# A change to a kernel

A Trainium2 kernel in raw Bass. Each change is traced through the code before it is run; then its result is given, and at the end why.

## The inputs

From the reference program:

~~~python
D_MODEL = 1024
BATCH = 1
SEQ = 256
DEPTH = 2
N_A_LAYERS = DEPTH // 2
N_B_LAYERS = DEPTH - N_A_LAYERS
HGRN_HEADS = 8
HGRN_DK = D_MODEL // HGRN_HEADS
HGRN_DV = D_MODEL // HGRN_HEADS
HGRN_CHUNK = 64
DIFF_HEADS = 8
DIFF_DH = D_MODEL // (2 * DIFF_HEADS)
DIFF_DV = 2 * DIFF_DH
Q_BLOCK = 128
N_EXPERTS = 16
N_GROUPS = 4
EXPERTS_PER_GROUP = N_EXPERTS // N_GROUPS
TOP_K = 2
D_EXPERT = 512
MOE_BLOCK = 128
DEEPNORM_ALPHA = (2.0 * DEPTH) ** 0.25
DEEPNORM_BETA = (8.0 * DEPTH) ** -0.25
LN_EPS = 1e-5
RMS_EPS = 1e-6
kernel_name = "yoco_hgrn2_diffattn_grouped_moe"
_drawn_inputs = setup_inputs
def setup_inputs(seed: int = 0) -> dict:
    key = jax.random.key(seed)
    ks = jax.random.split(key, 20)
    D = D_MODEL
    nrm = jax.random.normal
    f32 = jnp.float32
    d_a = HGRN_HEADS * HGRN_DK
    d_bq = 2 * DIFF_HEADS * DIFF_DH
    d_bv = DIFF_HEADS * DIFF_DV
    return {
        "x": nrm(ks[0], (BATCH, SEQ, D), f32),
        "a_w_in": nrm(ks[1], (N_A_LAYERS, D, 4 * d_a), f32) * D ** -0.5,
        "a_lb": nrm(ks[2], (N_A_LAYERS + 1, d_a), f32) * 0.1,
        "a_norm_g": 1.0 + 0.02 * nrm(ks[3], (N_A_LAYERS, HGRN_HEADS, HGRN_DV), f32),
        "a_w_out": nrm(ks[4], (N_A_LAYERS, d_a, D), f32) * d_a ** -0.5 * DEEPNORM_BETA,
        "kv_w": nrm(ks[5], (D, d_bq + d_bv), f32) * D ** -0.5,
        "b_w_q": nrm(ks[6], (N_B_LAYERS, D, d_bq), f32) * D ** -0.5,
        "b_lam": nrm(ks[7], (N_B_LAYERS, 4, DIFF_DH), f32) * 0.1,
        "b_subln_g": 1.0 + 0.02 * nrm(ks[8], (N_B_LAYERS, DIFF_DV), f32),
        "b_w_out": nrm(ks[9], (N_B_LAYERS, d_bv, D), f32) * d_bv ** -0.5 * DEEPNORM_BETA,
        "ln1_g": 1.0 + 0.02 * nrm(ks[10], (DEPTH, D), f32),
        "ln1_b": 0.02 * nrm(ks[11], (DEPTH, D), f32),
        "ln2_g": 1.0 + 0.02 * nrm(ks[12], (DEPTH, D), f32),
        "ln2_b": 0.02 * nrm(ks[13], (DEPTH, D), f32),
        "router_w": nrm(ks[14], (D, N_EXPERTS), f32) * D ** -0.5,
        "router_b": 0.01 * nrm(ks[15], (N_EXPERTS,), f32),
        "moe_w_gate": nrm(ks[16], (DEPTH, N_EXPERTS, D, D_EXPERT), f32) * D ** -0.5,
        "moe_w_up": nrm(ks[17], (DEPTH, N_EXPERTS, D, D_EXPERT), f32) * D ** -0.5,
        "moe_w_down": nrm(ks[18], (DEPTH, N_EXPERTS, D_EXPERT, D), f32) * D_EXPERT ** -0.5 * DEEPNORM_BETA,
    }
def setup_inputs(seed=0):
    import zlib
    import numpy as np
    out = dict(_drawn_inputs(seed))
    spreads = {}
    factors = {'a_norm_g': 4.729, 'b_subln_g': 5.101}
    for name, (base, spread) in spreads.items():
        noise = np.random.default_rng([zlib.crc32(name.encode()), seed]).standard_normal(out[name].shape)
        drawn = base * np.exp(spread * noise) if base else spread * noise
        out[name] = __import__('jax').numpy.asarray(drawn.astype(out[name].dtype))
    for name, factor in factors.items():
        out[name] = (out[name] * factor).astype(out[name].dtype)
    return out
~~~

## The kernel

This version passes the check below. Parts that the changes do not touch are left out, as marked.

~~~python
import itertools
import math
from contextlib import ExitStack
import concourse.bass as bass
from concourse import mybir
F32 = mybir.dt.float32
F32R = mybir.dt.float32r
BF16 = mybir.dt.bfloat16
I32 = mybir.dt.int32
ALU = mybir.AluOpType
ACT = mybir.ActivationFunctionType
AX = mybir.AxisListType
P = 128
D = 1024
T = 256
TT = T // P
KT = D // P
LAYERS = 2
HEADS = 8
CHUNK = 64
DH = 64
E = 16
GROUPS = 4
F = 512
FT = F // P
SLOTS = 64
PAIRS = E // 2
COLS = 512
CHUNK_SIZE = KT // 2 * COLS
SHARE = 32
ALPHA = (2.0 * LAYERS) ** 0.25
LAMBDA_INIT = 0.8 - 0.6 * math.exp(-0.3 * 1)
LN_EPS = 1e-5
RMS_EPS = 1e-6
BIG = 1e30
TINY = 1e-37
SCALE = DH ** -0.5
SMALL = 8 * 16
ROUTER = 7 * 16
LOG_EXP = "natural_log_exp_and_others"
(F0, F1, V0, V1, Q0, Q1, G0, G1, AO0, AO1, K0, BQ0, K1, BQ1, BV0, BV1, BO0, BO1) = range(18)
COLUMNS = (F0, F1, Q0, Q1, K0, BQ0, K1, BQ1)
PIECES = ([(n, part) for n in range(F0, G1 + 1) for part in range(2)]
          + [(AO0, 0), (AO1, 0), (AO0, 1), (AO1, 1)]
          + [(n, part) for n in range(K0, BV1 + 1) for part in range(2)]
          + [(BO0, 0), (BO1, 0), (BO0, 1), (BO1, 1)])
A_PIECES = PIECES.index((K0, 0))
HALF_K = KT // 2
RING = 12
# ... lines 50 to 56 stand in the diff
GATE, UP, DOWN = range(3)
BANK_A, BANK_B, BANK_C, BANK_D = 4, 5, 6, 7
TURN_BANKS = (BANK_C, BANK_D, 0, 1)
def chunk_of(matrix, part, e):
    return 4 * matrix + 2 * part + e
def piece_slot(i):
    return i % RING
def chunk_slot(layer, c):
    return (FIRST_CHUNK[layer] + c) % RING
def build(nc, ins, out):
    ctx = ExitStack()
    with ctx:
        def sb(name, shape, dt=F32):
            return ctx.enter_context(nc.sbuf_tensor(name, shape, dt))
        def sem(name):
            return ctx.enter_context(nc.semaphore(name))
        with nc.sbuf_tensor("ring_lo0", [P, RING // 2, HALF_K, COLS], F32R) as ring_lo0, \
                nc.sbuf_tensor("ring_lo1", [P, RING // 2, HALF_K, COLS], F32R) as ring_lo1, \
# ... lines 75 to 80 stand in the diff
        last_place = weights[:, RING + SPARE, :, :]
# ... lines 82 to 88 stand in the diff
        x = sb("x_sb", [P, TT, D])
        with nc.sbuf_tensor("x_lo", [P, KT, T], F32R) as x_lo:
            pass
        xT = sb("xT", [P, KT, T])
        ident = sb("ident", [P, P])
        causal = sb("causal", [P, P], I32)
        later = sb("later", [P, P], BF16)
        ones16 = sb("ones16", [P, P], BF16)
# ... lines 97 to 116 stand in the diff
        router_bias = sb("router_bias", [P, E])
        stats = sb("stats", [P, TT, 2, 6])
        mv = sb("mv", [P, TT, 2])
        rs = sb("rs", [P, 5, 2 * HEADS])
        ss = sb("ss", [P, 2 * HEADS])
        def at(place, *shape, parts=P, home=scratch):
            size = math.prod(shape)
            assert 0 <= place and place + size <= 54 * K
            ap = home[0:parts, place:place + size]
            names = "abc"[:len(shape)]
            if len(shape) == 1:
                return ap
            return ap.rearrange(f"p ({' '.join(names)}) -> p {' '.join(names)}", **dict(zip(names, shape)))
        v = last_place.rearrange("p k n -> p (k n)").rearrange("p (t n) -> p t n", t=TT)
        hb, hd, hk, hf = (at(8 * K * i, 4, 2 * T) for i in range(4))
        e2 = at(32 * K, 2, 2 * T)
        scm = at(36 * K, 2, 2 * T)
        o3 = at(40 * K, 3, D)
        o = o3[:, 0:TT, :]
        third = o3[:, 2, :].rearrange("p (a h n) -> p a h n", a=4, h=2)
        kbT, state = third[:, 0], third[:, 1]
        junk = at(52 * K, 2 * T)
        elast = sb("elast", [P, 4, 2, 2])
        iota_i = e2[:, 0, 0:T].bitcast(I32)
        ln2_gb = at(0, 2, D)
        g = at(8 * K, TT, D)
        y_hi = at(16 * K, KT, T, home=rounded)
        y_lo = at(24 * K, KT, T, home=rounded)
        kT = at(16 * K, KT, T)
        qT = at(24 * K, KT, T)
        s_ex = at(32 * K, 2, 2, 3 * P)
        TURNED = 6
        aT = [at(8 * K + 3 * P * i, 3, P) for i in range(TURNED - 1)] + [at(38 * K, 3, P)]
        amx = sb("amx", [P, 2, 4])
        asum = sb("asum", [P, HEADS, TT, 2])
        arec = sb("arec", [P, 2, TT, 2])
        floor = sb("floor", [P, TT, HEADS])
        rt = sb("rt", [P, 8, TT * E])
        fold = sb("fold", [P, E])
        rg = sb("rg", [P, 11, TT * E])
        round_e, round_c = (rg[0:1, row, 0:ROUNDS].bitcast(I32) for row in (2, 3))
        expert_f, before_f = rg[0:1, 4, 0:ROUNDS], rg[0:1, 5, 0:ROUNDS]
        versus = sb("versus", [P, TT * GROUPS, 4, 4])
        ended = versus[0:1, :, :, :].rearrange("p g a b -> p (g a b)").rearrange("p (r e) -> p r e", r=ROUNDS)
        slot = sb("slot", [P, TT, E])
        gate = sb("gate", [P, TT, E])
        slot_of = sb("slot_of", [P, TT, 4 * (PAIRS + 1)])
        gate_of = sb("gate_of", [P, TT, 4 * PAIRS])
        second_f = rg[:, 6, 0:PAIRS]
        second = sb("second", [1, PAIRS], I32)
# ... lines 167 to 174 stand in the diff
            ap = at(place[0], *shape, parts=parts, home=home)
# ... lines 176 to 184 stand in the diff
        hT = carve(FT, 2 * SLOTS)
# ... lines 186 to 205 stand in the diff
        x_in = [sem(f"x_in{half}") for half in range(2)]
        zeros_ready = sem("zeros_ready")
        w_first_in = sem("w_first_in")
        w_first = sem("w_first")
        small_in = sem("small_in")
        router_in = sem("router_in")
        ln_in = sem("ln_in")
        arrive = [sem(f"arrive{s}") for s in range(RING)]
        spare_in = [sem(f"spare_in{s}") for s in range(TWICE)]
        hi_ready = sem("hi_ready")
        lo_ready = sem("lo_ready")
        half_done = sem("half_done")
        proj_ready = sem("proj_ready")
        x_hi_ready = sem("x_hi_ready")
        x_hi_dve = sem("x_hi_dve")
        x_lo_ready = sem("x_lo_ready")
        out_sem = sem("out_sem")
        consts_ready = sem("consts_ready")
        pool_step = sem("pool_step")
        dve_step = sem("dve_step")
        act_step = sem("act_step")
        pcol_ready = sem("pcol_ready")
        lam_exp_ready = sem("lam_exp_ready")
        lam_sum_ready = sem("lam_sum_ready")
        tp_ready = sem("tp_ready")
        xT_act = sem("xT_act")
        xT_dve = sem("xT_dve")
        v_act = sem("v_act")
        v_dve = sem("v_dve")
        sg_ready = sem("sg_ready")
# ... lines 236 to 342 left out
        def by_k(ap):
            return ap.rearrange("p (k n) -> p k n", k=HALF_K)
        def from_rows(ap):
            return ap.rearrange("p (n k) -> p k n", k=HALF_K)
# ... lines 347 to 349 left out
        for i, n in enumerate((V0, V1, BV0, BV1)):
            taken[n, 0], taken[n, 1] = (v_act, i + 1), (v_dve, i + 1)
        for i, n in enumerate((Q0, Q1)):
            taken[n, 0], taken[n, 1] = (q_used, 2 * i + 1), (q_used, 2 * i + 2)
        for i, n in enumerate((G0, G1)):
            taken[n, 0], taken[n, 1] = (g_ready, 2 * i + 1), (g_ready, 2 * i + 2)
        for i, n in enumerate((K0, BQ0, K1, BQ1)):
            taken[n, 0], taken[n, 1] = (kq_act, i + 1), (kq_dve, i + 1)
        def ln_col(i, bias, k):
            layer, which = divmod(i, 2)
            if which == 0:
                return ln1_col[:, bias, layer, k:k + 1]
            col = 25 + (2 * bias + layer) * KT + k
            return pcol[:, col:col + 1]
        def loads_before(slot_, piece, layers):
            count = sum(piece_slot(i) == slot_ for i in range(piece))
            for layer in range(layers):
                count += sum((PAIRS // 2 if c < TWICE else PAIRS) for c in range(CHUNKS) if chunk_slot(layer, c) == slot_)
            return count
        def piece_arrival(i):
            slot_ = piece_slot(i)
            return arrive[slot_], 16 * (loads_before(slot_, i, int(i >= A_PIECES)) + 1)
        def chunk_arrival(layer, two, odd, c):
            if c < TWICE and odd:
                return spare_in[c], 16 * two + 16 * (PAIRS // 2 * layer + 1)
            slot_ = chunk_slot(layer, c)
            before = 16 * (loads_before(slot_, FIRST_CHUNK[layer], layer) + 1)
            return arrive[slot_], 16 * two + before if c < TWICE else 32 * two + 16 * odd + before
        def chunk_place(layer, odd, c):
            if c < TWICE and odd:
# ... lines 380 to 389 stand in the diff
            return (proj_ready, 2 * n + 2) if part else (half_done, n + 1)
        def chunk_read(number, matrix, part):
            if matrix == DOWN:
                return (yd_ps if part else down_half), number
            return (up_ps if matrix == UP else gate_ps), 2 * number - 1 + part
        GATHERS = PAIRS + 1
        def gathered(layer, two, odd):
            return GATHERS * layer + 2 * two + (3 if odd else 1)
        def picked(layer, two, odd):
            return (PAIRS // 2 + 1) * layer + two + (2 if odd else 1)
        def of_pair(ap, i):
            return ap.rearrange("p t (e i) -> p t e i", e=2)[:, :, :, i]
        def columns_of(odd):
            return slice(0, 2 * SLOTS) if odd else slice(2 * SLOTS, 4 * SLOTS)
        block = ctx.enter_context(nc.Block())
        @block.sync
        def _(sp):
            w_in, kv = ins["a_w_in"][0], ins["kv_w"]
            w_q, a_out, b_out = ins["b_w_q"][0], ins["a_w_out"][0], ins["b_w_out"][0]
            source = {F0: (w_in, D), F1: (w_in, D + COLS), V0: (w_in, 2 * D), V1: (w_in, 2 * D + COLS),
                      Q0: (w_in, 0), Q1: (w_in, COLS), G0: (w_in, 3 * D), G1: (w_in, 3 * D + COLS),
                      AO0: (a_out, 0), AO1: (a_out, COLS), K0: (kv, 0), K1: (kv, COLS), BQ0: (w_q, 0),
                      BQ1: (w_q, COLS), BV0: (kv, D), BV1: (kv, D + COLS), BO0: (b_out, 0), BO1: (b_out, COLS)}
            experts = (ins["moe_w_gate"], ins["moe_w_up"], ins["moe_w_down"])
            ROWS = HALF_K * P
            def load_piece(i):
                n, part = PIECES[i]
                w, first = source[n]
                w = w[part * ROWS:(part + 1) * ROWS, first:first + COLS].rearrange("(k p) n -> p k n", p=P)
                if i == 0:
# ... lines 420 to 423 left out
            def load_chunk(layer, index, odd, matrix, part, e):
                c = chunk_of(matrix, part, e)
                arrived = spare_in[c] if c < TWICE and odd else arrive[chunk_slot(layer, c)]
                w = experts[matrix]
                rows = w.shape[2] // 2
                w = w[layer, bass.ds(index + PAIRS * e, 1), part * rows:(part + 1) * rows, :]
                sp.dma_start(chunk_place(layer, odd, c).rearrange("p k n -> p (k n)"),
                             w.rearrange("one (p k) n -> p (one k n)", p=P)).then_inc(arrived, 16)
# ... lines 432 to 449 left out
            def load_small():
                sp.dma_start(prow[0:16, :], ins["a_lb"].rearrange("l (h d) -> (l h) d", d=P)).then_inc(small_in, 16)
                sp.dma_start(prow[16:24, :], ins["a_norm_g"][0]).then_inc(small_in, 16)
                sp.dma_start(prow[24:25, :], ins["b_subln_g"]).then_inc(small_in, 16)
                for i, name in enumerate(("ln2_g", "ln2_b")):
                    first = 25 + 2 * KT * i
                    sp.dma_start(prow[first:first + 2 * KT, :], ins[name].rearrange("l (k d) -> (l k) d", d=P)
                                 ).then_inc(small_in, 16)
                for i, name in enumerate(("ln1_g", "ln1_b")):
                    first = 25 + 4 * KT + 2 * KT * i
                    sp.dma_start(prow[first:first + 2 * KT, :], ins[name].rearrange("l (k d) -> (l k) d", d=P)
                                 ).then_inc(small_in, 16)
                sp.dma_start(lam_in[:, :, :].rearrange("p a d -> p (a d)"),
                             ins["b_lam"].rearrange("l a d -> l (a d)").broadcast_to([P, 4 * DH])).then_inc(small_in, 16)
            def load_router():
                for a in range(2):
                    half = slice(a * COLS, (a + 1) * COLS)
                    ks = slice(a * HALF_K, (a + 1) * HALF_K)
                    sp.dma_start(router[:, ks, :], ins["router_w"][half, :].rearrange("(k p) e -> p k e", p=P)
                                 ).then_inc(router_in, 16)
                    for j, name in enumerate(("ln1_g", "ln1_b")):
                        sp.dma_start(ln1_col[:, j, :, ks], ins[name][:, half].rearrange("l (p k) -> p l k", p=P)
                                     ).then_inc(router_in, 16)
                sp.dma_start(router_bias[:, :], ins["router_b"].rearrange("(a e) -> a e", a=1).broadcast_to([P, E])
                             ).then_inc(router_in, 16)
            for i in range(A_PIECES):
                if i < 2:
                    cols = slice(i * COLS, (i + 1) * COLS)
                    sp.dma_start(x[:, :, cols], ins["x"][0, :, cols].rearrange("(t p) n -> p t n", p=P)).then_inc(x_in[i], 16)
                if i >= RING:
                    sp.wait_ge(*multiplied(i - RING))
                load_piece(i)
                if i == 4:
                    load_small()
                if i == 8:
                    load_router()
            def load_part(layer, index, odd, matrix, part, es, pairs):
                sp.wait_ge(*chunk_read(PAIRS * layer + pairs, matrix, part))
                for e in es:
                    load_chunk(layer, index, odd, matrix, part, e)
            def load_step(layer, p, odd, order):
                for matrix, part, es in order:
                    if chunk_of(matrix, part, es[0]) < TWICE:
                        load_part(layer, p + 1, 1 - odd, matrix, part, es, p)
                    else:
# ... lines 495 to 502 stand in the diff
                for c in range(CHUNKS):
                    matrix, rest = divmod(c, 4)
                    part, e = divmod(rest, 2)
                    sp.wait_ge(*multiplied(last - RING + c))
                    load_chunk(layer, 0, 0, matrix, part, e)
                    if c == 7:
                        load_chunk(layer, 1, 1, GATE, 1, 1)
                    if c == 8:
                        if layer:
                            sp.wait_ge(x_affine, 2)
                        load_chunk(layer, 1, 1, UP, 0, 0)
                    if c > 8:
# ... lines 515 to 520 stand in the diff
                for p in range(1, PAIRS):
                    if p == 1:
                        load_step(layer, p, p % 2, NEXT_GATES[0:1])
# ... lines 524 to 538 stand in the diff
                        row = ins[name][layer:layer + 1, :]
                        sp.dma_start(ln2_gb[:, j, :], row.broadcast_to([P, D])).then_inc(ln_in, 16)
                if layer == 0:
                    for i in range(A_PIECES, len(PIECES)):
                        c = i - A_PIECES
                        matrix, rest = divmod(c, 4)
                        if c < CHUNKS:
                            sp.wait_ge(*chunk_read(PAIRS - (c < TWICE), matrix, rest // 2))
                        else:
# ... lines 548 to 553 stand in the diff
                else:
                    sp.wait_ge(*chunk_read(PAIRS * LAYERS, UP, 1))
                    load_ln()
                    load_overflow(layer)
            sp.wait_ge(x_final, 1)
            sp.dma_start(out[0, 0:P, :], x[:, 0, :]).then_inc(out_sem, 16)
            for cols, finished_by in ((slice(0, LAST), (x_final, 2)), (slice(LAST, D), (x_final_pool, 1))):
                sp.wait_ge(*finished_by)
                sp.dma_start(out[0, P:2 * P, cols], x[:, 1, cols]).then_inc(out_sem, 16)
            sp.wait_ge(out_sem, 16 * 3)
        @block.gpsimd
        def _(pool):
            steps = [0]
            def step(instr):
                steps[0] += 1
                instr.then_inc(pool_step, 1)
                pool.wait_ge(pool_step, steps[0])
            step(pool.memset(ones[:, :], 1.0))
            pool.affine_select(out=ident[:, :], in_=ones[:, :], compare_op=ALU.is_equal, fill=0.0,
                               base=0, pattern=[[-1, P]], channel_multiplier=1).then_inc(consts_ready, 1)
            pool.wait_ge(consts_ready, 1)
            step(pool.memset(ones16[:, :], 1.0))
            pool.affine_select(out=later[:, :], in_=ones16[:, :], compare_op=ALU.is_gt, fill=0.0,
                               base=0, pattern=[[1, P]], channel_multiplier=-1).then_inc(consts_ready, 1)
            step(pool.memset(causal[:, :], 1))
            step(pool.affine_select(out=causal[:, :], in_=causal[:, :], compare_op=ALU.is_ge, fill=0.0,
                                    base=0, pattern=[[1, P]], channel_multiplier=-1))
            step(pool.memset(seg[:, :], 1.0))
            pool.memset(seg[:, :].rearrange("p (c n) -> p c n", n=CHUNK)[:, :, 0:1], 0.0).then_inc(consts_ready, 1)
            step(pool.tensor_copy(ident16[:, :], ident[:, :]))
# ... lines 584 to 586 left out
            step(pool.iota(iota_i, pattern=[[1, T]], base=1, channel_multiplier=0))
# ... lines 588 to 597 left out
            for layer in range(LAYERS):
                for bias in range(2):
                    first = 25 + 4 * KT + (2 * bias + layer) * KT
                    pool.tensor_tensor(scaled_router[:, :, layer, bias, :], router[:, :, :],
                                       pcol[:, first:first + KT].unsqueeze(2).to_broadcast([P, KT, E]),
# ... lines 603 to 607 left out
            def affine(i):
# ... lines 609 to 618 left out
                for j, op in enumerate((ALU.mult, ALU.add)):
                    last = pool.tensor_tensor(x[:, :, :], x[:, :, :],
                                              ln_gb[:, j, :].unsqueeze(1).to_broadcast([P, TT, D]), op)
# ... lines 622 to 624 left out
            for layer in range(LAYERS):
                def weigh(two, odd):
# ... lines 627 to 630 left out
                    pool.tensor_tensor(pick_g[:, :, :, :], pick[:, :, quarters, :].bitcast(F32),
                                       gate_of[:, :, bass.ds(4 * i, 4)].unsqueeze(3).to_broadcast([P, TT, 4, SHARE]),
                                       ALU.mult).then_inc(pickg_ready, 1)
                def weigh_first():
                    pool.wait_ge(put_ps, PAIRS * layer + 1)
                    pool.wait_ge(pick_ready, picked(layer, 0, 0))
                    pool.tensor_tensor(pick_g.rearrange("p t (e h) s -> p t e (h s)", e=2),
# ... lines 638 to 652 left out
                step(pool.tensor_copy(xr_hi, x[:, :, :]))
                pool.tensor_tensor(xr_lo, x[:, :, :], xr_hi.bitcast(F32), ALU.subtract).then_inc(xs_ready, 1)
# ... lines 655 to 660 left out
            last_cols = x[:, 1, LAST:D]
            step(pool.tensor_tensor(last_cols, last_cols, ln2_gb[:, 0, LAST:D], ALU.mult))
            pool.tensor_tensor(last_cols, last_cols, ln2_gb[:, 1, LAST:D], ALU.add).then_inc(x_final_pool, 1)
        @block.scalar
        def _(act):
# ... lines 666 to 680 left out
            def rounded_and_whole(pair):
                act.wait_ge(tp_ready, 4 * 2 + pair + 1)
                for dst, ready in ((x_hi, x_hi_ready), (xT, xT_act)):
                    for j in range(2):
                        k = 2 * pair + j
                        last = nc.scalar.activation(dst[:, k, :], ps[:, TURN_BANKS[pair], j * T:(j + 1) * T], ACT.Identity,
# ... lines 687 to 693 left out
            def normalise_last():
                act.wait_ge(ln_stat, 4)
                act.wait_ge(centred, 2)
                nc.scalar.activation(x[:, 1, LAST:D], ps[:, 3, LAST - COLS:COLS], ACT.Identity, scale=rs[:, 2, 1:2],
                                     bias=rs[:, 4, 1:2]).then_inc(z_final, 1)
            def normalise_for_experts(i, t, half):
# ... lines 700 to 702 left out
                nc.scalar.activation(xn[:, t, cols].rearrange("p (k n) -> p k n", k=HALF_K),
                                     x[:, t, cols].rearrange("p (n k) -> p k n", k=HALF_K), ACT.Identity,
# ... lines 705 to 733 left out
            def mixed_high(call, bank, scale):
                act.wait_ge(tp_ready, 4 * call + bank + 1)
                for j in range(2):
                    k = 2 * bank + j
                    last = nc.scalar.activation(y_hi[:, k, :], ps[:, bank, j * T:(j + 1) * T],
# ... lines 739 to 798 left out
            take(V1, 0, v[:, 0, COLS:D], v_act)
# ... lines 800 to 826 left out
            def moe(layer):
                def overflow():
                    count = act.value_load(rounds[0:1, 0:1], min_val=1, max_val=ROUNDS)
                    with act.If(count > 1):
                        with act.Fori(1, count, 1):
# ... lines 832 to 835 left out
                            for k in range(HALF_K):
                                last = nc.scalar.activation(o_xe[:, k, :], ps[:, BANK_C, k * P:k * P + SLOTS],
# ... lines 838 to 843 left out
                            nc.scalar.activation(o_put[:, :], ps[:, BANK_C, 0:T], ACT.Copy, accum_out=o_gslot[:, 0:1]
# ... lines 845 to 850 left out
                            nc.scalar.activation(o_ys[0:SLOTS, :], ps[0:SLOTS, BANK_A, :], ACT.Copy,
# ... lines 852 to 865 left out
                nc.scalar.activation(xr_hi.rearrange("p t n -> p (t n)"), xn.rearrange("p t n -> p (t n)"),
                                     ACT.Copy).then_inc(xr_ready, 1)
                nc.scalar.preload_act_table(ACT.Silu)
                def experts(two, odd):
# ... lines 870 to 872 left out
                    nc.scalar.activation(silu[:, :], ps[:, BANK_A, :], ACT.Silu).then_inc(silu_ready, 1)
# ... lines 874 to 881 left out
                    nc.scalar.activation(silu[:, 0:T], ps[:, BANK_B if odd else BANK_A, 0:T], ACT.Copy,
# ... lines 883 to 975 left out
            take(BV1, 0, v[:, 0, COLS:D], v_act)
# ... lines 977 to 996 left out
        def _(dve):
# ... lines 998 to 1010 left out
            def rounded_and_whole(pair):
                dve.wait_ge(tp_ready, 4 * 2 + pair + 1)
                for dst, ready in ((x_hi, x_hi_dve), (xT, xT_dve)):
                    for j in range(2):
                        k = 2 * pair + j
                        last = V.tensor_scalar(dst[:, k, :], ps[:, TURN_BANKS[pair], j * T:(j + 1) * T], ln_col(1, 0, k),
# ... lines 1017 to 1028 left out
            def layer_norm(i, rt_call, final=False):
# ... lines 1030 to 1045 left out
                if final:
                    for t, half, end in ((0, 1, D), (1, 0, LAST)):
# ... lines 1048 to 1098 left out
            for i in range(2):
                step(V.tensor_tensor(lam_p[:, i, :], lam_in[:, 2 * i, :], lam_in[:, 2 * i + 1, :], ALU.mult))
                V.reduce_sum(lam[:, i:i + 1], lam_p[:, i, :], axis=AX.X).then_inc(lam_sum_ready, 1)
            dve.wait_ge(pcol_ready, 1)
            step(V.tensor_copy(pcol[:, :], ps[:, 0, 0:ROWS_IN]))
# ... lines 1104 to 1117 left out
            def forget(hp):
                dve.wait_ge(sg_ready, hp + 1)
                for h in range(2):
                    head = 2 * hp + h
                    part = hb[:, hp, h * T:(h + 1) * T]
# ... lines 1123 to 1128 left out
            def decay_sums(hp):
# ... lines 1130 to 1132 left out
                step(V.tensor_tensor_scan(b, seg[:, :], b, 0.0, ALU.mult, ALU.add))
# ... lines 1134 to 1183 left out
            def mixed(call, number, half, scale):
                bank = 2 * half + 1
                dve.wait_ge(tp_ready, 4 * call + bank + 1)
                for j in range(2):
                    k = 2 * bank + j
                    last = V.tensor_scalar(y_hi[:, k, :], ps[:, bank, j * T:(j + 1) * T], scale(k), None, ALU.mult)
# ... lines 1190 to 1192 left out
                for k in range(4 * half, 4 * half + 4):
                    last = V.scalar_tensor_tensor(y_lo[:, k, :], ps[:, k // 2, (k % 2) * T:(k % 2 + 1) * T], scale(k),
# ... lines 1195 to 1211 left out
            take(V1, 1, v[:, 1, COLS:D], v_dve)
# ... lines 1213 to 1236 left out
            V.reduce_sum(router_sums[:, :, :, :].rearrange("p l b e -> p (l b e)"),
                         ps[:, 2, :].rearrange("p (k n) -> p n k", k=KT), axis=AX.X).then_inc(sums_ready, 1)
# ... lines 1239 to 1250 left out
            def pick_two(pair):
                V.tensor_tensor(pick[:, :, :, :],
                                iota[:, 0:SHARE].unsqueeze(1).unsqueeze(1).to_broadcast([P, TT, 8, SHARE]),
                                slot_of[:, :, bass.ds(4 * pair, 8)].unsqueeze(3).to_broadcast([P, TT, 8, SHARE]),
                                ALU.is_equal).then_inc(pick_ready, 1)
            def share_out():
# ... lines 1257 to 1261 left out
                V.scalar_tensor_tensor(by[0], slot[:, :, seconds], -float(SHARE), slot[:, :, firsts], ALU.add, ALU.subtract)
# ... lines 1263 to 1266 left out
                V.tensor_scalar(quarter(slot_of, 3), slot[:, :, seconds], -float(SHARE), None, ALU.add)
                step(V.tensor_tensor(by[1], by[1], shared, ALU.mult))
                V.scalar_tensor_tensor(quarter(slot_of, 0), slot[:, :, firsts], -float(SHARE), by[0], ALU.add, ALU.add)
                V.tensor_tensor(quarter(gate_of, 0), gate[:, :, firsts], by[1], ALU.add)
                step(V.scalar_tensor_tensor(slot[:, :, seconds], shared, -float(SHARE), slot[:, :, seconds], ALU.mult, ALU.add))
# ... lines 1272 to 1274 left out
            def route(layer):
# ... lines 1276 to 1300 left out
                NG = TT * GROUPS
                four = sel.rearrange("p (g e) -> p g e", e=4)
                other, this = (four.unsqueeze(axis).to_broadcast([P, NG, 4, 4]) for axis in (2, 3))
                step(V.tensor_tensor(versus[:, :, :, :], other, this, ALU.subtract))
# ... lines 1305 to 1311 left out
                other, this = (sums.unsqueeze(axis).to_broadcast([P, TT, GROUPS, GROUPS]) for axis in (2, 3))
                step(V.tensor_tensor(versus[:, 0:TT, :, :], other, this, ALU.subtract))
# ... lines 1314 to 1331 left out
                step(V.scalar_tensor_tensor(second_f[:, 1:PAIRS], ps[:, BANK_B, N + 1:N + PAIRS], SHARE + 0.5,
# ... lines 1333 to 1335 left out
                step(V.scalar_tensor_tensor(count_f[0:1, 0, PAIRS:E], second_f[0:1, 0:PAIRS], -float(SHARE),
                                            ps[0:1, BANK_B, N + PAIRS:N + E], ALU.mult, ALU.add))
                step(V.tensor_scalar(count_f[0:1, 1, :], count_f[0:1, 0, :], float(SLOTS), None, ALU.is_gt))
                for c in range(2, T // SLOTS):
# ... lines 1340 to 1354 left out
            def moe(layer):
                def overflow():
                    count = dve.value_load(rounds[0:1, 0:1], min_val=1, max_val=ROUNDS)
                    with dve.If(count > 1):
                        with dve.Fori(1, count, 1) as r:
                            e = dve.value_load(round_e[0:1, bass.ds(r - 1, 1)], min_val=0, max_val=E - 1)
                            c = dve.value_load(round_c[0:1, bass.ds(r - 1, 1)], min_val=1, max_val=T // SLOTS - 1)
                            dve.wait_ge(o_free, done)
                            V.tensor_tensor(o_pick, iota[:, bass.ds(SLOTS * c, SLOTS)].unsqueeze(1).unsqueeze(1)
# ... lines 1364 to 1367 left out
                            V.tensor_tensor(o_pick_g, o_pick.bitcast(F32),
# ... lines 1369 to 1371 left out
                            V.tensor_copy(by_k(o_rows[:, COLS:D]), from_rows(ps[:, BANK_D, :])).then_inc(orows_dve, 1)
                            dve.wait_ge(oxd_ps, done)
                            for k in range(HALF_K, KT):
                                kk = k - HALF_K
                                last = V.tensor_scalar(o_xe[:, k, :], ps[:, BANK_D, kk * P:kk * P + SLOTS],
# ... lines 1377 to 1383 left out
                            V.tensor_scalar(o_put[:, :], ps[:, BANK_C, 0:T], 0.0, None, ALU.is_gt).then_inc(oput_done, 1)
                            dve.wait_ge(oy_ps, done)
                            V.tensor_scalar(o_ys[SLOTS:P, :], ps[SLOTS:P, BANK_A, :], o_gslot[SLOTS:P, 0:1], None,
# ... lines 1387 to 1397 left out
                V.tensor_tensor(xr_lo, xn, xr_hi.bitcast(F32), ALU.subtract).then_inc(xr_ready, 1)
                share_out()
                def experts(two, odd):
# ... lines 1401 to 1407 left out
                    V.tensor_tensor(tiles(hid[:, :], 2), by_tile(ps[:, BANK_B, :], 2), by_tile(silu[:, :], 2),
# ... lines 1409 to 1414 left out
                    V.tensor_scalar(put[:, :], ps[:, BANK_B if odd else BANK_A, 0:T], 0.0, None, ALU.is_gt
# ... lines 1416 to 1510 left out
            take(BV1, 1, v[:, 1, COLS:D], v_dve)
# ... lines 1512 to 1525 left out
        def _(pe):
            mm = nc.tensor.matmul
            def turn(src, t, k, bank=None):
                first = (k % 2) * T + t * P
                return nc.tensor.transpose(ps[:, k // 2 if bank is None else bank, first:first + P],
                                           src[:, t, k * P:(k + 1) * P], ident[:, :])
            def turn_normed():
                for half in range(2):
                    for t in range(TT):
                        pe.wait_ge(x_half[t], half + 1)
                        for k in range(HALF_K * half, HALF_K * (half + 1)):
# ... lines 1537 to 1553 left out
            def piece(i, after=()):
# ... lines 1555 to 1566 left out
                for number, (w, xs) in enumerate(((hi, his), (hi, los), (lo, his))):
# ... lines 1568 to 1571 left out
                    if i == number == 0:
                        for ks in (range(2), range(2, HALF_K)):
                            if ks.start:
                                pe.wait_ge(hi_ready, 1)
                            for j, c, k in itertools.product(range(2), range(2), ks):
                                mm(ps[:, 4 + j, c * T:(c + 1) * T], w[:, k, (2 * j + c) * P:(2 * j + c + 1) * P], xs[:, k, :],
                                   start=c == 0 and k == 0, stop=k == HALF_K - 1, skip_group_check=True)
                    for j in range(0 if i == number == 0 else 2):
# ... lines 1580 to 1583 left out
                        if n in COLUMNS:
                            for c in range(2):
                                for k in range(HALF_K):
                                    first = (2 * j + c) * P
                                    last = mm(ps[:, bank, c * T:(c + 1) * T], w[:, k, first:first + P],
                                              xs[:, HALF_K * part + k, :], start=opens and c == 0 and k == 0,
                                              stop=closes and k == HALF_K - 1, skip_group_check=True)
                        else:
                            for k in range(HALF_K):
                                last = mm(ps[:, bank, :], xs[:, HALF_K * part + k, j * P:(j + 1) * P], w[:, k, :],
                                          start=opens and k == 0, stop=closes and k == HALF_K - 1, skip_group_check=True)
# ... lines 1595 to 1600 left out
            def turn_input(half):
                pe.wait_ge(x_in[half], 16)
                for t in range(TT):
                    for k in range(HALF_K * half, HALF_K * (half + 1)):
# ... lines 1605 to 1614 left out
            def scores(hp):
# ... lines 1616 to 1625 left out
                for u in range(4):
                    h, t = divmod(u, 2)
                    first = u * P
                    kb = h * T + (2 * CHUNK if t else 3 * CHUNK)
                    qb = h * T + (0 if t else CHUNK)
# ... lines 1631 to 1633 left out
                for h in range(2):
                    last = nc.tensor.transpose(ps[:, 1, h * P:(h + 1) * P], hk[:, hp, h * T:h * T + P], ident[:, :])
# ... lines 1636 to 1666 left out
            nc.tensor.transpose(ps[:, 0, 0:ROWS_IN], prow[:, :], ident[0:ROWS_IN, 0:ROWS_IN]).then_inc(pcol_ready, 1)
# ... lines 1668 to 1698 left out
            def moe(layer):
                pe.wait_ge(consts_ready, 4)
                for t in range(TT):
                    pe.wait_ge(res_done, 4 * layer + 3 + t)
                    for k in range(KT):
# ... lines 1704 to 1707 left out
                for t in range(TT):
                    for k in range(KT):
# ... lines 1710 to 1735 left out
                def weight_of(who, odd, matrix, part, k):
                    home, first, other = chunk_places(layer, odd, chunk_of(matrix, part, 0))
                    return home[:, bass.ds(who * (other - first) + first + k * COLS, COLS)]
# ... lines 1739 to 1741 left out
                def add_up(t, js=(0, 1)):
                    for part in (ys_hi, ys_lo):
                        for j in js:
                            last = mm(ps[:, 2 * t + j, :], put[:, t * P:(t + 1) * P], part[:, j * COLS:(j + 1) * COLS],
                                      start=False, stop=True, skip_group_check=True)
                    return last
                def gather_first():
                    for k in range(KT):
# ... lines 1750 to 1756 left out
                def gather(ks, banks):
                    for j, k in enumerate(ks):
                        first = (j % 2) * 4 * SLOTS
                        terms = [(t, part) for t in range(TT) for part in (xr_hi, xr_lo)]
# ... lines 1761 to 1764 left out
                rows_of = [slice(q * SHARE, (q + 1) * SHARE) for q in range(4)]
                def into_hidden(bank, two, odd, matrix, ends, who):
                    for part in range(2):
# ... lines 1768 to 1771 left out
                        for k in range(HALF_K):
                            for rows, w in zip(rows_of, (weight_of(who, odd, matrix, part, k),
# ... lines 1774 to 1776 left out
                                last = mm(ps[rows, bank, :], own[:, HALF_K * part + k, rows], w,
                                          start=part == 0 and k == 0, stop=part == 1 and k == HALF_K - 1)
                        last.then_inc(ends, 1)
                def out_of_hidden(two, odd, part, who, bank_d_free=None):
                    arrived(two, odd, DOWN, part)
                    for cols, bank in enumerate((BANK_C, BANK_D)):
                        if cols and bank_d_free is not None:
# ... lines 1784 to 1802 left out
                def experts(two, odd):
# ... lines 1804 to 1809 left out
                    into_hidden(BANK_B, two, odd, UP, up_ps, who)
# ... lines 1811 to 1833 left out
                    for t in range(TT):
                        last = nc.tensor.transpose(ps[:, BANK_B if odd else BANK_A, t * P:(t + 1) * P],
                                                   pick_g[:, t, :, :].rearrange("p e s -> p (e s)"), ident[:, :])
# ... lines 1837 to 1846 left out
                def add_residual(t, j):
                    for part in (xr_hi, xr_lo):
# ... lines 1849 to 1866 left out
            def overflow(layer):
                lower, upper = slice(0, SLOTS), slice(SLOTS, P)
                count = pe.value_load(rounds[0:1, 0:1], min_val=1, max_val=ROUNDS)
                with pe.If(count > 1):
                    with pe.Fori(1, count, 1):
                        pe.wait_ge(op_ready, done)
                        terms = [(t, part) for t in range(TT) for part in (xr_hi, xr_lo)]
                        for half, bank, ready in ((0, BANK_C, orows_c_ps), (1, BANK_D, orows_d_ps)):
                            for n, (t, part) in enumerate(terms):
                                last = mm(ps[:, bank, :], o_pick[:, t, :, :].rearrange("p e s -> p (e s)"),
                                          part[:, t, half * COLS:(half + 1) * COLS], start=n == 0, stop=n == 3)
                            last.then_inc(ready, 1)
                        for half, bank, rows_ready, ready in ((0, BANK_C, orows_act, oxc_ps), (1, BANK_D, orows_dve, oxd_ps)):
                            pe.wait_ge(rows_ready, done)
                            for j in range(HALF_K):
                                k = HALF_K * half + j
# ... lines 1883 to 1886 left out
                        for part, ready in enumerate((oxe_act, oxe_dve)):
                            pe.wait_ge(ready, done)
                            for kk in range(HALF_K):
                                k = HALF_K * part + kk
                                for rows, matrix in ((lower, GATE), (upper, UP)):
                                    last = mm(ps[rows, BANK_A, :], o_xe[:, k, :], o_weight(matrix, part)[:, kk, :],
                                              start=k == 0, stop=k == KT - 1)
                        last.then_inc(ogu_ps, 1)
                        pe.wait_ge(opg_ready, done)
                        for t in range(TT):
                            last = nc.tensor.transpose(ps[:, BANK_C, t * P:(t + 1) * P],
                                                       o_pick_g[:, t, :, :].rearrange("p e s -> p (e s)"), ident[:, :])
# ... lines 1899 to 1915 left out
                        for t in range(TT):
                            for half, rows in enumerate((lower, upper)):
                                last = mm(ps[:, 2 * t + half, :], o_put[rows, t * P:(t + 1) * P], o_ys[rows, :],
# ... lines 1919 to 1932 left out
            def attention_scores(h):
# ... lines 1934 to 1941 left out
                for c in range(2):
                    part = slice(c * DH, (c + 1) * DH)
                    mm(ps[:, c, 0:P], qT[part, h, 0:P], kT[part, h, 0:P], start=True, stop=False, skip_group_check=True)
                    mm(ps[:, c, P:3 * P], qT[part, h, P:T], kT[part, h, :], start=False, stop=False, skip_group_check=True)
# ... lines 1946 to 1973 left out
            def attend(scores=None, turns=(), outs=()):
                def between():
                    if scores is not None:
# ... lines 1977 to 2004 left out
def kernel(**inputs):
# ... lines 2006 to 2015 left out
    out = nc.dram_tensor("out", (1, T, D), _mybir.dt.float32, kind="ExternalOutput").ap()
# ... lines 2017 to 2019 left out
~~~

## The check

Each version is built for the chip and then run in the instruction-level simulator with its race detector on. The run must end, and the outputs must be finite and agree with the reference within bounds. A version can fail by a data race, a semaphore race, a deadlock, NaN or inf, wrong values, a read of memory that it has not written, or a refusal by the build. The simulator fills memory that was never written with NaN and refuses most reads of bytes that still belong to an earlier tile.

## Change 1, to the kernel above

~~~diff
--- before.py
+++ after.py
@@ -50,7 +50,7 @@
 CHUNKS = 12
 HI = 3
 SPARE = 4
-TWICE = 7
+TWICE = 8
 LAST = COLS + 64
 ROUNDS = 8
 FIRST_CHUNK = (A_PIECES, len(PIECES))
@@ -75,6 +75,10 @@
                 nc.sbuf_tensor("w_hi", [P, HI, HALF_K, COLS], F32R) as w_hi, \
                 nc.sbuf_tensor("x_hi", [P, KT, T], F32R) as x_hi:
             pass
+        K = 256
+        with nc.sbuf_tensor("before_tail", [P, (RING + SPARE) * CHUNK_SIZE], F32R), \
+                nc.sbuf_tensor("tail", [P, CHUNK_SIZE + 54 * K], F32) as tail:
+            pass
         weights = sb("weights", [P, RING + SPARE + 1, HALF_K, COLS])
         ring = weights[:, 0:RING, :, :]
         spare = weights[:, RING:RING + SPARE, :, :]
@@ -82,7 +86,6 @@
         def low_part(i):
             half, slot_ = divmod(piece_slot(i), RING // 2)
             return (ring_lo0, ring_lo1)[half][:, slot_, :, :]
-        K = 256
         with nc.sbuf_tensor("rounded", [P, 54 * K], F32R) as rounded:
             pass
         scratch = sb("scratch", [P, 54 * K])
@@ -97,20 +100,23 @@
         ones = sb("ones", [P, P])
         zeros16 = sb("zeros16", [P, P], BF16)
         iota = sb("iota", [P, T])
-        seg = sb("seg", [P, 2 * T])
+        with nc.sbuf_tensor("early_r", [P, 4 * K], F32R) as early_r:
+            pass
+        early = sb("early", [P, 4 * K])
+        seg = early[:, 0:2 * T]
         ident16 = sb("ident16", [P, P], BF16)
         ident_r = sb("ident_r", [P, P], F32R)
         amask = sb("amask", [P, P], BF16)
         margin = sb("margin", [P, 4, 4])
         both = sb("both", [P, TT * E], BF16)
         ROWS_IN = 25 + 8 * KT
-        prow = sb("prow", [ROWS_IN, P])
+        prow = early[0:ROWS_IN, 3 * K + P:4 * K]
         pcol = sb("pcol", [P, ROWS_IN])
         lb = sb("lb", [P, 2 * HEADS])
         ln1_col = sb("ln1_col", [P, 2, LAYERS, KT])
-        lam_in = sb("lam_in", [P, 4, DH])
+        lam_in = early[:, 2 * K:3 * K].rearrange("p (a d) -> p a d", a=4)
         lam = sb("lam", [P, 8])
-        lam_p = sb("lam_p", [P, 2, DH])
+        lam_p = early[:, 3 * K:3 * K + P].rearrange("p (a d) -> p a d", a=2)
         router = sb("router", [P, KT, E])
         scaled_router = sb("scaled_router", [P, KT, LAYERS, 2, E])
         router_sums = sb("router_sums", [P, LAYERS, 2, E])
@@ -167,8 +173,8 @@
         count_f = sb("count_f", [1, 4, E])
         rounds = sb("rounds", [1, 1], I32)
         xn = v
-        LATE = (0, 46 * K)
-        late = [at(first, HALF_K, COLS) for first in LATE] + [last_place]
+        LATE = (CHUNK_SIZE, CHUNK_SIZE + 46 * K, 0, CHUNK_SIZE + 38 * K)
+        late = [tail[:, first:first + CHUNK_SIZE].rearrange("p (k n) -> p k n", k=HALF_K) for first in LATE]
         xr_lo = x_lo[:, :, :].rearrange("p k t -> p (k t)").rearrange("p (t n) -> p t n", t=TT)
         place = [8 * K]
         def carve(*shape, parts=P, home=scratch):
@@ -176,9 +182,11 @@
             place[0] += math.prod(shape)
             return ap
         pick = carve(TT, 8, SHARE, home=rounded)
-        pick_g = carve(TT, 4, SHARE)
+        pick_g = early[:, 2 * K:3 * K].rearrange("p (t q s) -> p t q s", t=TT, q=4)
+        put = early_r[:, 3 * K:4 * K]
+        xe_place = place[0]
         xe = carve(KT, 4 * SLOTS)
-        silu = carve(F)
+        silu = early[:, 0:F]
         lgT = silu[:, 0:T].rearrange("p (t n) -> p t n", t=TT)
         hid_place = place[0]
         hid = carve(F)
@@ -186,20 +194,19 @@
         ln1_gb = at(place[0], 2, D)
         ys_hi = carve(D, home=rounded)
         ys_lo = carve(D, home=rounded)
-        put = carve(T, home=rounded)
+        xr_hi = carve(TT, D, home=rounded)
+        assert place[0] == 38 * K
         gslot = sb("gslot", [P, 1])
-        o_pick = carve(TT, 2, SLOTS, home=rounded)
-        o_pick_g = carve(TT, 2, SLOTS)
-        o_ys = at(place[0], COLS)
-        o_xe = carve(KT, SLOTS)
+        o_pick = at(xe_place, TT, 2, SLOTS, home=rounded)
+        o_pick_g = at(xe_place + K, TT, 2, SLOTS)
+        o_ys = at(xe_place + 2 * K, COLS)
+        o_xe = at(xe_place + 2 * K, KT, SLOTS)
         o_rows = at(hid_place, D)
         o_h, o_silu = hid[0:SLOTS, :], hid
         o_hT = at(hid_place + F, FT, SLOTS)
         o_put = at(hid_place + F + FT * SLOTS, T)
         o_gslot = sb("o_gslot", [P, 1])
-        xr_hi = carve(TT, D, home=rounded)
-        assert place[0] == 46 * K
-        o_weights = [spare[:, c, :, :] for c in range(SPARE)] + late[1:]
+        o_weights = [spare[:, c, :, :] for c in range(SPARE)] + late[1:3]
         def o_weight(matrix, part):
             return o_weights[2 * matrix + part]
         ps = ctx.enter_context(nc.psum_tensor("ps", [P, 8, COLS], F32))
@@ -380,10 +387,9 @@
                 return spare[:, c, :, :] if c < SPARE else late[c - SPARE]
             return ring[:, chunk_slot(layer, c), :, :]
         def chunk_places(layer, odd, c):
-            if odd and c == SPARE:
-                return scratch, *LATE
-            first, other = ((RING + min(i, SPARE) if odd and i < TWICE else chunk_slot(layer, i)) * CHUNK_SIZE
-                            for i in (c, c + 1))
+            if odd and SPARE <= c < TWICE:
+                return tail, *LATE[c - SPARE:c - SPARE + 2]
+            first, other = ((RING + i if odd and i < TWICE else chunk_slot(layer, i)) * CHUNK_SIZE for i in (c, c + 1))
             return weights[:, :, :, :].rearrange("p s k n -> p (s k n)"), first, other
         def multiplied(i):
             n, part = PIECES[i]
@@ -495,8 +501,7 @@
                         load_part(layer, p, odd, matrix, part, es, p)
             BOTH = (0, 1)
             NEXT_GATES = ((GATE, 0, BOTH), (GATE, 1, BOTH))
-            NEXT_UPS = ((UP, 0, BOTH), (UP, 1, (0,)))
-            LAST_UP = ((UP, 1, (1,)),)
+            NEXT_UPS = ((UP, 0, BOTH), (UP, 1, BOTH))
             DOWNS = ((DOWN, 0, BOTH), (DOWN, 1, BOTH))
             for layer in range(LAYERS):
                 last = (A_PIECES, len(PIECES))[layer]
@@ -515,6 +520,7 @@
                         load_chunk(layer, 1, 1, GATE, *divmod((last - RING + c) % HI, 2))
                     if c == 10:
                         load_chunk(layer, 1, 1, UP, 0, 1)
+                        load_chunk(layer, 1, 1, UP, 1, 1)
                 for j, name in enumerate(("ln1_g", "ln1_b")):
                     row = ins[name][layer:layer + 1, :]
                     sp.dma_start(ln1_gb[:, j, :], row.broadcast_to([P, D])).then_inc(ln_in, 16)
@@ -524,15 +530,15 @@
                         sp.wait_ge(xe_ps, GATHERS * layer + 1)
                         sp.wait_ge(xr_ready, 2 * layer + 2)
                         load_chunk(layer, 1, 1, UP, 1, 0)
-                        order = NEXT_GATES[1:] + NEXT_UPS + LAST_UP + DOWNS
+                        order = NEXT_GATES[1:] + NEXT_UPS + DOWNS
                     elif p < 3:
-                        order = NEXT_GATES + NEXT_UPS + LAST_UP + DOWNS
+                        order = NEXT_GATES + NEXT_UPS + DOWNS
                     elif p < 5:
-                        order = LAST_UP + NEXT_GATES + DOWNS + NEXT_UPS
+                        order = NEXT_GATES + DOWNS + NEXT_UPS
                     elif p < PAIRS - 1:
-                        order = LAST_UP + DOWNS + NEXT_GATES + NEXT_UPS
+                        order = DOWNS + NEXT_GATES + NEXT_UPS
                     else:
-                        order = LAST_UP + DOWNS
+                        order = DOWNS
                     load_step(layer, p, p % 2, order)
                 def load_ln():
                     for j, name in enumerate(("ln2_g", "ln2_b")):
@@ -548,6 +554,7 @@
                             sp.wait_ge(*multiplied(i - RING))
                         load_piece(i)
                         if c == 7:
+                            sp.wait_ge(*chunk_read(PAIRS, UP, 1))
                             load_ln()
                         if c == CHUNKS - 1:
                             load_overflow(layer)
~~~

### Trace

1. The hunks in order.
- `TWICE = 8`: chunk 7 (UP, part 1, e 1) gains a second place; adds `spare_in[7]`, changes `loads_before` and `chunk_arrival`.
- New transient `before_tail` (F32R) and `tail` (F32), `K` moved up.
- `seg`, `prow`, `lam_in`, `lam_p` become slices of `early`; `early_r` is its F32R alias.
- `LATE` has four offsets into `tail`.
- `pick_g`, `silu` move to `early`, `put` to `early_r`; `xr_hi` moves down; `o_pick`, `o_pick_g`, `o_ys` and `o_xe` overlay `xe`; `o_weights` takes `late[1:3]`.
- `chunk_places` returns `tail` for odd chunks 4 to 7.
- `LAST_UP` goes; chunk 7 joins `NEXT_UPS`; a load of chunk 7 for pair 1 is added at `c == 10`.
- A wait `chunk_read(PAIRS, UP, 1)` precedes `load_ln()` in layer 0.

2. Aliases. `CHUNK_SIZE` = 4·512 = 2048 floats. `before_tail` covers 16 chunks, so `tail` starts at `last_place` (chunk 16 of `weights`), if freed blocks are handed out again from the same base, as the existing `ring_lo0`/`weights` and `rounded`/`scratch` aliases require. `scratch` follows `weights`, so `tail[2048 + n]` is `scratch[n]`. The transient peak is (17·2048 + 13824)·4 = 194,560 bytes, equal to `weights` plus `scratch`. `LATE` maps to scratch 0, scratch 46K, `last_place`, scratch 38K. The first three are the old places; 38K to 46K (K = 256 floats) is new.

3. Space. Removed floats per partition: `seg` 512, `prow` 128, `lam_in` 256, `lam_p` 128, total 1024. `early` is 4K = 1024. Net growth is zero. Slices: `seg` 0:512, `lam_in` 512:768, `lam_p` 768:896, `prow` 896:1024, disjoint.

4. Carving from 8K: `pick` 2·8·32 = 512 to 10K; `xe` 2048 to 18K; `hid` to 20K; `hT` to 22K; `ys_hi` to 26K; `ys_lo` to 30K; `xr_hi` 2048 to 38K. The assert holds. `ln1_gb` sits at 22K to 30K. `o_pick` 10K, `o_pick_g` 11K, `o_xe`/`o_ys` 12K to 14K, all inside `xe`. `o_put` is 21K to 22K.

5. Chunk 7 counts. Layer 0: `FIRST_CHUNK` = 20, `chunk_slot(0, 7)` = 27 % 12 = 3. Ring loads: pair 0 in the c loop, pairs 2, 4, 6 from steps p = 1, 3, 5, four loads, matching `PAIRS // 2` in `loads_before`. Spare loads: pair 1 at `c == 10`, pairs 3, 5, 7 from p = 2, 4, 6; `spare_in[7]` targets 16, 32, 48, 64, then 80 to 128 in layer 1. At p = 7 only `DOWNS` run. Each step waits `chunk_read(PAIRS*layer + p, UP, 1)`, `up_ps` ≥ 2p, which covers pair p−1, the last reader of that place. The counts agree.

6. `chunk_places` for odd UP: c = 4 gives `LATE[0:2]` = (2048, 13824); c = 6 gives (0, 11776). `weight_of` reads at most 11776 + 1536 + 512 = 13824 or 13824 + 2048 = 15872 = size of `tail`. In bounds. For odd GATE part 1, c = 2, 3 give chunks 14, 15. The DMA writes these bytes as `tail` and the PE reads them as `tail`, so writer and reader share a name.

7. What does the early load of chunk 7 overwrite? Scratch 38K to 46K holds half of `scm` (36K to 40K), `o` (40K to 48K) and, in layer 1, `aT[5]` = `at(38 * K, 3, P)`. At `c == 10` the only new guard is `multiplied(last - RING + 10)`: piece 18 = (AO0, 1), `proj_ready` ≥ 2·8 + 2 = 18; in layer 1 piece 30 = (BO0, 1). Piece (AO0, 1) multiplies `y_hi`/`y_lo` rows k 4 to 7, which `mixed_high` and `mixed` produce from transposes; (AO0, 0) took k 0 to 3 earlier on the PE. Every head's output in `o` must therefore have been transposed first, and `scm` and `aT` are consumed before `o` is final. The existing load of chunk 5 to 46K, which overlaps `o` and `third`, sits at this same wait. Later readers of `o` would be in omitted lines; none is printed.

8. `ln1_gb` moved from 25K–33K to 22K–30K, over `y_hi` (16K–24K) and `y_lo` (24K–32K). Its DMA is issued after c = 11, `multiplied(19)` = (AO1, 1), the last reader of both. `xr_hi` at 30K–38K overlaps `y_lo`, `e2`, `s_ex`, `scm`; it is written after normalisation, downstream of the same projection.

9. Removed `LAST_UP`. At p = 7 it held the wait `chunk_read(7, UP, 1)`. `load_ln` writes `ln2_gb` at scratch 0–8K, chunk 4 of pair 7. Before, the `c == 7` wait was `chunk_read(PAIRS - 0, UP, 1)` = `up_ps` ≥ 16. Now `c < TWICE` gives ≥ 14, right for ring slot 3 (last reader pair 6) but too early for `load_ln`. The added line restores ≥ 16. Layer 1 already waits `chunk_read(16, UP, 1)`.

10. Deadlock? At p = 1 the order now waits `up_ps` ≥ 2 once, then `down_half` 1. At p = 3: gates need `gate_ps` ≥ 6, downs of pair 3 need pair 2's, ups need `up_ps` ≥ 6 from pair 2, whose chunks came at p = 1. At p = 5 the downs of pair 5 wait on pair 4, loaded earlier. No wait depends on a later load.

11. `early` reuse. `seg` is read by the layer-0 scan; `lgT` is written in routing and `silu` in the expert loop, after the projection. `lam_in`, `lam_p` and `prow` are read by early VectorE and PE instructions; `pick_g` and `put` are written after `pick_ready` and `put_ps`, far downstream through semaphores. `put` is written and read under `early_r`, F32R as under `rounded`, and the address is 4-byte aligned. `silu[:, 0:T]` and `put` stay disjoint. Are the early values needed in layer 1? The printed readers are `pcol` and `lam`, which stay separate.

12. Overflow buffers over `xe`. `o_pick` is written under `rounded` after `dve.wait_ge(o_free, done)`. For the first round the guard lies in omitted lines. `o_rows` and `o_h` already overlay `hid`, and `o_weights` overlay the spare chunks; overflow likely runs after the expert loop has finished with `xe`. `late[1:3]` is 46K and `last_place`, unchanged. In layer 0 `xe` (10K–18K) overlaps `g` and `kT`; the old `o_*` places at 34K–38K overlapped `s_ex` likewise, and the ordering against attention is not printed.

13. Weighing. Space is neutral, aliases line up, arrival counts match, and the wait lost at `c == 7` is restored. No fault follows from the printed lines. The riskiest new access is the DMA of chunk 7 into scratch 38K–46K at `c == 10`, closed by `sp.wait_ge(*multiplied(last - RING + c))`. A possible race there or in the overflow overlay ranks as the remaining risk. The version is expected to pass.

Verdict before the run: it passes the check (chance of passing: 70 in 100).

### Result

The version passed the check.

## Why change 1 passed

A near version read memory that it had not written, or went out of bounds:

~~~text
RuntimeError: Attempt to read data for sbuf tensor tail (id: 11) accessed memory that's potentially conflicting with
  - scratch (line 70, 
~~~

From that version to this one:

~~~diff
--- before.py
+++ after.py
@@ -174,6 +174,6 @@
         rounds = sb("rounds", [1, 1], I32)
         xn = v
-        LATE = (0, 46 * K, last_place, 38 * K)
-        late = [first if first is last_place else at(first, HALF_K, COLS) for first in LATE]
+        LATE = (CHUNK_SIZE, CHUNK_SIZE + 46 * K, 0, CHUNK_SIZE + 38 * K)
+        late = [tail[:, first:first + CHUNK_SIZE].rearrange("p (k n) -> p k n", k=HALF_K) for first in LATE]
         xr_lo = x_lo[:, :, :].rearrange("p k t -> p (k t)").rearrange("p (t n) -> p t n", t=TT)
         place = [8 * K]
@@ -389,5 +389,5 @@
         def chunk_places(layer, odd, c):
             if odd and SPARE <= c < TWICE:
-                return tail, *(0 if first is last_place else CHUNK_SIZE + first for first in LATE[c - SPARE:c - SPARE + 2])
+                return tail, *LATE[c - SPARE:c - SPARE + 2]
             first, other = ((RING + i if odd and i < TWICE else chunk_slot(layer, i)) * CHUNK_SIZE for i in (c, c + 1))
             return weights[:, :, :, :].rearrange("p s k n -> p (s k n)"), first, other
~~~

The odd UP pair of chunks 6 and 7 lies in two tensors, `last_place` in `weights` and 38K of `scratch`, while `weight_of` reaches both through one `bass.ds` on one `home`. `tail` spans them, and `chunk_places` hands it to the PE: `return tail, *LATE[c - SPARE:c - SPARE + 2]`.

The deciding rule comes from the message and the check: the simulator refused a read under `tail` as conflicting with `scratch`. The Trainium skill does not say this. The line that satisfies the rule is `late = [tail[:, first:first + CHUNK_SIZE]...]`, since `load_chunk` writes through `chunk_place`, which returns `late[c - SPARE]`. DMA and matmul then share the name `tail`.

The near version gave the PE the same offsets (2048, 13824, 0, 11776) but built `late` with `at(first, HALF_K, COLS)`, whose home is `scratch`, and with `last_place`. The refused read is likely the UP part 0 matmul of pair 1; the message names no instruction. The original kernel had matching names: `return scratch, *LATE` for chunks 4 and 5, `weights` for chunks 6 and 7.

A second weak point was `load_ln`, which overwrites chunk 4 of pair 7. The wait at `c == 7` fell from `up_ps` ≥ 16 to ≥ 14, and the added `chunk_read(PAIRS, UP, 1)` restores 16. A version without that line: not run. On the chip: not run.

The trace in hindsight. The forecast was right. Step 6 decided it ("writer and reader share a name"), with step 9 on the restored wait; step 13 ranked the 38K load as riskier than the naming.

Step 7 is false at "in layer 1 piece 30 = (BO0, 1)": `len(PIECES)` is 36, so 36 − 12 + 10 = 34 is (BO0, 1), and piece 30 is (BV1, 0). The argument holds with 34.

Step 2 rested on a guess about allocation; steps 7, 8, 11 and 12 rested on left-out lines. The pass settles, for the simulator, the `tail` and `early_r` aliases and the load into 38K–46K. It does not show whether the overflow rounds ran, so the overlay on `xe` stays open.

To carry over. When a change introduces an alias tensor so that one dynamic slice can span two buffers, check that the DMA filling those bytes uses the same tensor name as the matmul reading them. When a constant such as `TWICE` moves, recompute every wait that contains it and check what else was issued behind that wait.
